# A change to a kernel

A Trainium2 kernel in raw Bass. Each change is traced through the code before it is run; then its result is given, and at the end why.

## The inputs

From the reference program:

~~~python
D_MODEL = 1024
BATCH = 1
SEQ = 512
DEPTH = 1
DEC_BATCH = 8
DEC_SEQ = 4
PAST_LEN = 4096
PAGE_SIZE = 128
MIX_WIDTH = D_MODEL
POOL_WIDTH = MIX_WIDTH // 2
POOL_WINDOWS = (2, 4, 8, 16)
POOL_GROUPS = len(POOL_WINDOWS)
POOL_GROUP_DIM = POOL_WIDTH // POOL_GROUPS
POOL_BUF = max(POOL_WINDOWS) - 1
SGU_WIDTH = MIX_WIDTH - POOL_WIDTH
SGU_HEADS = 4
SGU_HEAD_DIM = SGU_WIDTH // SGU_HEADS
CHUNK = 128
IN_WIDTH = POOL_WIDTH + 2 * SGU_WIDTH
N_EXPERTS = 32
TOP_K = 4
D_FF = D_MODEL
SWIGLU_LIMIT = 7.0
SWIGLU_ALPHA = 1.702
MOE_BLOCK = 128
PLE_DIM = 256
RMS_EPS = 1e-6
LN_EPS = 1e-5
kernel_name = "hybrid_pool_sgu_moe_decoder_step"
_drawn_inputs = setup_inputs
def setup_inputs(seed: int = 0) -> dict:
    key = jax.random.key(seed)
    ks = jax.random.split(key, 32)
    f32 = jnp.float32
    nrm = lambda k, shape, scale: jax.random.normal(k, shape, f32) * scale
    return {
        "x_prompt": nrm(ks[0], (BATCH, SEQ, D_MODEL), 1.0),
        "x_sample": nrm(ks[1], (DEC_BATCH, DEC_SEQ, D_MODEL), 1.0),
        "state_pool": nrm(ks[2], (DEPTH, DEC_BATCH, POOL_BUF, POOL_WIDTH), 1.0),
        "p_prompt": nrm(ks[3], (DEPTH, BATCH, SEQ, PLE_DIM), 1.0),
        "p_sample": nrm(ks[4], (DEPTH, DEC_BATCH, DEC_SEQ, PLE_DIM), 1.0),
        "norm_mix": 1.0 + nrm(ks[5], (DEPTH, D_MODEL), 0.01),
        "w_in": nrm(ks[6], (DEPTH, D_MODEL, IN_WIDTH), D_MODEL ** -0.5),
        "w_pool": nrm(ks[7], (DEPTH, POOL_GROUPS, POOL_GROUP_DIM, POOL_GROUP_DIM), POOL_GROUP_DIM ** -0.5),
        "pool_scale": 1.0 + nrm(ks[8], (DEPTH, POOL_GROUPS, POOL_GROUP_DIM), 0.1),
        "sgu_ln_g": 1.0 + nrm(ks[9], (DEPTH, SGU_HEADS, SGU_HEAD_DIM), 0.01),
        "sgu_ln_b": nrm(ks[10], (DEPTH, SGU_HEADS, SGU_HEAD_DIM), 0.01),
        "sgu_w": nrm(ks[11], (DEPTH, SGU_HEADS, CHUNK, CHUNK), CHUNK ** -0.5),
        "sgu_b": 1.0 + nrm(ks[12], (DEPTH, SGU_HEADS, CHUNK), 0.1),
        "w_out": nrm(ks[13], (DEPTH, MIX_WIDTH, D_MODEL), MIX_WIDTH ** -0.5),
        "norm_ffn": 1.0 + nrm(ks[14], (DEPTH, D_MODEL), 0.01),
        "w_router": nrm(ks[15], (DEPTH, D_MODEL, N_EXPERTS), D_MODEL ** -0.5),
        "b_router": nrm(ks[16], (DEPTH, N_EXPERTS), 0.01),
        "w_up": nrm(ks[17], (DEPTH, N_EXPERTS, D_MODEL, 2 * D_FF), D_MODEL ** -0.5),
        "b_up": nrm(ks[18], (DEPTH, N_EXPERTS, 2 * D_FF), 0.01),
        "w_down": nrm(ks[19], (DEPTH, N_EXPERTS, D_FF, D_MODEL), D_FF ** -0.5),
        "b_down": nrm(ks[20], (DEPTH, N_EXPERTS, D_MODEL), 0.01),
        "w_ple_gate": nrm(ks[21], (DEPTH, D_MODEL, D_MODEL), D_MODEL ** -0.5),
        "w_ple_proj": nrm(ks[22], (DEPTH, PLE_DIM, D_MODEL), PLE_DIM ** -0.5),
        "norm_final": 1.0 + nrm(ks[23], (D_MODEL,), 0.01),
    }
def setup_inputs(seed=0):
    import zlib
    import numpy as np
    out = dict(_drawn_inputs(seed))
    spreads = {}
    factors = {'sgu_ln_g': 19.588,
     'sgu_ln_b': 65.024,
     'b_up': 8.0,
     'b_down': 59.875,
     'norm_final': 194.799,
     'norm_mix': 2.748,
     'norm_ffn': 10.959,
     'b_router': 8.0}
    for name, (base, spread) in spreads.items():
        noise = np.random.default_rng([zlib.crc32(name.encode()), seed]).standard_normal(out[name].shape)
        drawn = base * np.exp(spread * noise) if base else spread * noise
        out[name] = __import__('jax').numpy.asarray(drawn.astype(out[name].dtype))
    for name, factor in factors.items():
        out[name] = (out[name] * factor).astype(out[name].dtype)
    return out
~~~

## The kernel

This version passes the check below. Parts that the changes do not touch are left out, as marked.

~~~python
from contextlib import ExitStack
import concourse.bass as bass
from concourse import mybir
F32 = mybir.dt.float32
F32R = mybir.dt.float32r
I32 = mybir.dt.int32
U32 = mybir.dt.uint32
ALU = mybir.AluOpType
ACT = mybir.ActivationFunctionType
AX = mybir.AxisListType
P = 128
RING = 6
SPLIT = 3
UP_CHUNKS = 8
# ... lines 15 to 18 left out
def build(nc, x_prompt, x_sample, state_pool, p_prompt, p_sample, norm_mix, w_in, w_pool, pool_scale,
# ... lines 20 to 22 left out
    SEQ, D = x_prompt.shape[1:]
    DB, DS = x_sample.shape[:2]
    NS = DB * DS
    T = SEQ + NS
    TT = SEQ // P + 1
    LAST = TT - 1
    NT = [P] * LAST + [NS]
    PW = state_pool.shape[3]
    PB = state_pool.shape[2]
    G = PW // P
    WINDOWS = (2, 4, 8, 16)
    KD = D // P
    IN = w_in.shape[2]
    SG = (IN - PW) // 2
    E = w_router.shape[2]
    FF = w_down.shape[2]
    TOPK = 4
# ... lines 40 to 45 left out
    EXT = LEAD + SEQ + DB * SB
# ... lines 47 to 49 left out
    y4_dram = nc.dram_tensor("expert_rows", [T * TOPK, D], F32, kind="Internal").ap()
# ... lines 51 to 53 left out
    with ctx:
        def sb(name, shape, dt=F32, scope=ctx):
            return scope.enter_context(nc.sbuf_tensor(name, shape, dt))
        def sem(name):
            return ctx.enter_context(nc.semaphore(name))
# ... lines 59 to 67 left out
        over_pos = sb("over_pos", [P, TT, TOPK])
# ... lines 69 to 78 left out
        with ExitStack() as s:
            xTh = sb("xTh", [P, KD, T], F32R, scope=s)
        with ExitStack() as s:
            bias_hl = sb("bias_hl", [P, 2 * FF + D], F32R, scope=s)
# ... lines 83 to 88 left out
        with ExitStack() as s:
            ple1 = sb("ple1", [P, D], scope=s)
# ... lines 91 to 99 stand in the diff
            gate = sb("gate", [P, 2, D], scope=s)
# ... lines 101 to 104 left out
        sb("rest_of_xT", [P, KD * TT * P - KP * D - TT * PD - KP * T - T])
        with ExitStack() as s:
# ... lines 107 to 112 stand in the diff
            w_u_lo = sb("w_u_lo", [P, KD, SG], F32R, scope=s)
        with ExitStack() as s:
# ... lines 115 to 122 left out
        with ExitStack() as s:
# ... lines 124 to 134 left out
            with ExitStack() as s2:
                v_sb = sb("v_sb", [P, TT, SG], scope=s2)
# ... lines 137 to 144 left out
            with ExitStack() as s2:
                w_pool_sb = sb("w_pool_sb", [P, G, P], scope=s2)
# ... lines 147 to 153 stand in the diff
            ln_b = sb("ln_b", [P, SG], scope=s)
            state_sb = sb("state_sb", [P, PW], scope=s)
# ... lines 156 to 179 left out
            ones = sb("ones", [P, P], scope=s)
            before = sb("before", [P, P], scope=s)
            logits = sb("logits", [P, TT, E], scope=s)
# ... lines 183 to 187 left out
            exp_sum = sb("exp_sum", [P, TT], scope=s)
# ... lines 189 to 195 stand in the diff
            over_from = sb("over_from", [P, E], scope=s)
        assert KP * D + TT * PD + KP * T + TT * TOPK * E >= TT * SG + 2 * EXT + 2 * T
        with ExitStack() as s:
            w_hi = sb("w_hi", [P, SPLIT, 2 * FF], F32R, scope=s)
            w_lo = sb("w_lo", [P, SPLIT, 2 * FF], F32R, scope=s)
# ... lines 201 to 211 left out
            oh_up = sb("oh_up", [P, P], F32R, scope=s)
# ... lines 213 to 227 left out
        w_z_hi = (w_z_hi0, w_z_hi1)
        w_z_halves = [slice(i * KD // 2, (i + 1) * KD // 2) for i in range(2)]
# ... lines 230 to 232 left out
        YB = 2
# ... lines 234 to 243 stand in the diff
        for t in range(TT):
# ... lines 245 to 253 left out
        JOB = {name: n for n, (name, _) in enumerate(JOBS)}
        EMPTIED = {}
# ... lines 256 to 258 left out
        s_job = sem("job_filled")
        s_emptied = {"A": sem("job_emptied_act"), "V": sem("job_emptied_dve")}
        def bank(name, b=0):
            return ps[:, 2 * (JOB[name] % 4) + b, :]
        def banks(name):
            n = 2 * (JOB[name] % 4)
            return ps[:, n:n + 2, :]
        def job_free(pe, name):
            n = JOB[name]
            if n >= 4:
                old, who = JOBS[n - 4]
                pe.wait_ge(s_emptied[who], EMPTIED[old])
        def job_filled(eng, name):
            eng.wait_ge(s_job, JOB[name] + 1)
        ld = {n: sem("ld_" + n) for n in (
            "gain w_v w_z w_u small pool_w state sgu ln w_out gain2 router bias ple p gain_f w_out2 w_out3".split())}
        s_x = [sem(f"ld_x_{t}") for t in range(TT)]
        s_ident = sem("ident_made")
        s_const = sem("constants_made")
# ... lines 278 to 293 left out
        s_xrow = [sem(f"xn_rows_stored_{t}") for t in range(TT)]
        s_top = sem("tops")
        s_exp = sem("exps")
        s_mask = sem("masks")
# ... lines 298 to 300 left out
        s_out = sem("outputs_stored")
# ... lines 302 to 319 left out
        s_xhi = sem("xT_hi_ready")
        s_xlo = sem("xT_lo_ready")
        s_oh = sem("bias_picks_ready")
        s_glu = sem("glu_ready")
        s_lin = sem("lin_ready")
# ... lines 325 to 329 left out
        s_y = sem("y_rows_ready")
# ... lines 331 to 337 stand in the diff
        s_wul = sem("w_u_low_part")
# ... lines 339 to 354 left out
        gu = ps[:, 0:4, :].rearrange("p a b -> p (a b)")
# ... lines 356 to 410 left out
        def _(sp):
# ... lines 412 to 433 left out
            load(sgu_bias[:].rearrange("p h i -> p (h i)"), sgu_b.rearrange("a h i -> (a h i)").partition_broadcast(P), "small")
# ... lines 435 to 443 stand in the diff
            sp.wait_ge(s_job, JOB[("u", G - 1)] + 1)
            load(w_out_b[:, 0:KD // 4, :], w_out_v[:, 1, 0:KD // 4, :], "w_out2")
            load(w_out_b[:, KD // 4:, :], w_out_v[:, 1, KD // 4:, :], "w_out3")
            def raw_free(J, s):
                if isinstance(J, int):
                    sp.wait_ge(s_job, JOB[("u", G - 1) if s in (RING - 2, RING - 1) else ("out", LAST)] + 1)
# ... lines 450 to 454 left out
            def load_up(J, s, e, c):
                raw_free(J, s)
                sp.dma_start(raw[:, s % RING, :], up_dram[bass.ds(e * UP_CHUNKS + c, 1), :, :].rearrange(
                    "a p n -> p (a n)")).then_inc(ring[s % RING], 16)
# ... lines 459 to 470 left out
            sp.wait_ge(s_mix, 2 * G)
            sp.wait_ge(s_out, 16 * STORES)
            for t in range(TT):
                if t == LAST - 1:
                    sp.wait_ge(s_bias, 4)
# ... lines 476 to 484 stand in the diff
            with sp.Fori(0, E - 1) as J:
                step(J, J + 1, J)
            sp.wait_ge(s_route, 1)
# ... lines 488 to 519 left out
        def _(pool):
            chain = [0]
            def link(ins):
                chain[0] += 1
                ins.then_inc(s_pchain, 1)
                pool.wait_ge(s_pchain, chain[0])
# ... lines 526 to 552 left out
            pool.iota(expert_iota[:], pattern=[[1, E]], base=0, channel_multiplier=0,
                      allow_small_or_imprecise_dtypes=True).then_inc(s_const, 1)
            pool.iota(slot_iota[:], pattern=[[1, P]], base=0, channel_multiplier=0,
                      allow_small_or_imprecise_dtypes=True).then_inc(s_const, 1)
            pool.iota(block_iota[:], pattern=[[1, NBLK]], base=0, channel_multiplier=0,
                      allow_small_or_imprecise_dtypes=True).then_inc(s_const, 1)
            link(pool.iota(row_code[:], pattern=[[TOPK * P, TT], [1, TOPK]], base=-NO_ROW, channel_multiplier=TOPK,
# ... lines 560 to 571 stand in the diff
                                   ALU.pow).then_inc(s_lnr, 1)
            pool.wait_ge(s_lnr, TT)
            pool.wait_ge(s_ext0, 2)
            for g in range(G):
                job_emptied = EMPTIED[("z", g)]
                pool.wait_ge(s_emptied["A"], job_emptied)
                pool.wait_ge(s_emptied["V"], EMPTIED[("misc", 0)])
# ... lines 579 to 581 left out
                for i in range(g + 1):
# ... lines 583 to 585 left out
                    ins = pool.tensor_tensor(dst[:, lo:EXT], src[:, lo:EXT], src[:, lo - sh:EXT - sh], ALU.add)
# ... lines 587 to 644 left out
        def _(act):
            act.dma_start(gain[:], norm_mix[0].partition_broadcast(P)).then_inc(ld["gain"], 16)
            def square1(t):
                act.wait_ge(s_x[t], 16)
                if t == LAST:
                    act.wait_ge(s_resid0, 1)
# ... lines 651 to 675 stand in the diff
            act.wait_ge(s_emptied["V"], EMPTIED[("misc", 0)])
# ... lines 677 to 720 left out
            for t in range(TT):
# ... lines 722 to 727 left out
                act.activation(h2T[:, t % 2, :, :], banks(("h2T", t)).rearrange("p a (b n) -> p (a b) n", n=P),
                               ACT.Copy).then_inc(s_emptied["A"], 1)
            for t in range(3):
                p_transposed(t)
            def hi_part(J, s):
                wait_landed(act, J, s)
                wait_split_used(act, s_hused, J, s)
# ... lines 735 to 750 stand in the diff
            job_filled(act, name)
            act.activation(ple0[:], banks(name).rearrange("p a n -> p (a n)"), ACT.Copy).then_inc(s_emptied["A"], 1)
            job_filled(act, ("gatesT", 0))
            act.activation(gatesT[:], banks(("gatesT", 0)).rearrange("p a n -> p (a n)")[:, 0:T], ACT.Copy).then_inc(s_gthi, 1)
            def xT_high(u):
                act.wait_ge(s_xtp, u + 1)
                act.activation(xT_hi[:].rearrange("p k n -> p (k n)"), tp, ACT.Copy).then_inc(s_xhi, 1)
# ... lines 758 to 831 left out
        def _(pe):
            pe.wait_ge(s_ident, 1)
            def transposes(name, src):
# ... lines 835 to 837 left out
                mm.then_inc(s_job, 1)
# ... lines 839 to 848 stand in the diff
                job_free(pe, name)
                pe.wait_ge(s_wpart, 1)
                pe.wait_ge(ld["state"], 48)
# ... lines 852 to 866 left out
            for what, t in START:
# ... lines 868 to 872 left out
                elif what == "misc":
# ... lines 874 to 880 stand in the diff
                    for b in range(2):
                        half = slice(b * HT, (b + 1) * HT)
                        pe.matmul(bank(name, b)[:, 0:HT], w_hi_of(k)[:, cols], xTh[:, k, half], start=(k == 0), stop=False,
                                  skip_group_check=True)
# ... lines 885 to 892 stand in the diff
                                       stop=(k == KD - 1), skip_group_check=True)
# ... lines 894 to 902 stand in the diff
            for g in range(G):
                pe.transpose(bank(name)[0:PB, g * P:(g + 1) * P], ext[:, g, LEAD + SEQ - PB:LEAD + SEQ], ident[:])
            for g in range(G):
                mm = pe.transpose(bank(name, 1)[0:NS, g * P:(g + 1) * P], new_cols[:, g, :], ident[:])
            mm.then_inc(s_job, 1)
            pe.wait_ge(s_wuh, 1)
# ... lines 909 to 915 stand in the diff
                pe.matmul(bank(name), w_pool_sb[:, g, :], diff[:, 0:SEQ], start=True, stop=True)
                pe.matmul(bank(name, 1)[:, 0:NS], w_pool_sb[:, g, :], diff[:, SEQ:T], start=True, stop=True).then_inc(s_job, 1)
# ... lines 918 to 920 left out
                pe.wait_ge(s_emptied["V"], EMPTIED[("blockw", 0)])
                for t in range(LAST):
                    pe.matmul(bank(name)[:, t * P:(t + 1) * P], v_sb[:, t, g * P:(g + 1) * P], wsT[:, g, :], start=True, stop=True)
                pe.matmul(bank(name, 1)[:, 0:NS], v_sb[0:NS, LAST, g * P:(g + 1) * P], block_w[0:NS, g, :],
# ... lines 925 to 931 stand in the diff
                if half == 0:
                    job_free(pe, name)
                for b in range(2):
                    for k in range(w_z_halves[half].start, w_z_halves[half].stop):
# ... lines 936 to 943 left out
                        mm = pe.matmul(bank(name, b)[0:n, :], rows_k, w, start=(k == 0), stop=(k == KD - 1),
                                       skip_group_check=True)
# ... lines 946 to 973 left out
            h2_transposes(LAST)
# ... lines 975 to 996 stand in the diff
            for k in range(TOPK):
# ... lines 998 to 1001 left out
            mm.then_inc(s_job, 1)
# ... lines 1003 to 1020 left out
            def over_slots():
                for k in range(TOPK):
                    pe.wait_ge(s_picks, TOPK + k + 1)
                    for t in range(TT):
                        mm = pe.matmul(over_sum, picks[:, k, t, :], over_rows[:, t, k, :],
                                       start=(k == 0 and t == 0), stop=(k == TOPK - 1 and t == LAST))
                mm.then_inc(s_overps, 1)
            def x_transposes(u):
# ... lines 1029 to 1031 left out
                elif u == 1:
                    pe.wait_ge(s_xlo, 1)
# ... lines 1034 to 1036 left out
            def a_transposes(u):
                pe.wait_ge(s_act, u + 1)
                pe.wait_ge(s_xlo, u + 2)
# ... lines 1040 to 1048 stand in the diff
                                           start=(fresh and xs == 0 and base == 0), stop=False, skip_group_check=True)
                mm.then_inc(s_hused, 1)
            def lo_products(J, s, out, parts, last):
                wait_lo(pe, J, s)
                for k, (xh, xl, base, width) in enumerate(parts):
                    for c in range(0, width, 512):
# ... lines 1055 to 1075 stand in the diff
                hi_products(J, s, *dn_args(c), fresh=(c == 0))
# ... lines 1077 to 1083 left out
            def step(J, has_dn=True):
                up_start(J + 1)
                for c in range(UP_CHUNKS):
                    up_hi(J, UP_CHUNKS + c, c)
                    if c > 0:
# ... lines 1089 to 1094 stand in the diff
                    if c == 0:
# ... lines 1096 to 1103 left out
            pe.wait_ge(s_emptied["A"], TOTAL["A"])
# ... lines 1105 to 1119 stand in the diff
                step(J)
# ... lines 1121 to 1173 left out
        def _(dve):
            chain = [0]
            def link(ins):
                chain[0] += 1
                ins.then_inc(s_chain, 1)
                dve.wait_ge(s_chain, chain[0])
            dve.wait_ge(s_ident, 1)
# ... lines 1181 to 1187 stand in the diff
                if t >= 2:
# ... lines 1189 to 1194 stand in the diff
                for h in range(G):
                    ins = dve.bn_stats(stats[0:n, h, :], v_sb[0:n, t, h * P:(h + 1) * P])
                link(ins)
                for h in range(G):
                    ins = dve.bn_aggr(mean_var[0:n, t, h, :], stats[0:n, h, :])
                link(ins)
                dve.tensor_scalar(ln_var[0:n, t, :], mean_var[0:n, t, :, 1], LN_EPS, None, ALU.add).then_inc(s_lnv, 1)
# ... lines 1202 to 1230 left out
            def gating_out(g):
# ... lines 1232 to 1238 left out
                dve.tensor_tensor(gated[:, SEQ:].rearrange("p (b s) -> p b s", b=DB),
                                  bank(name, 1)[:, 0:NS].rearrange("p (b s) -> p b s", b=DB),
                                  sgu_bias[:, g:g + 1, 0:DS].to_broadcast([P, DB, DS]), ALU.add).then_inc(s_emptied["V"], 1)
                dve.wait_ge(s_emptied["V"], EMPTIED[name])
# ... lines 1243 to 1250 stand in the diff
            name = ("misc", 0)
            job_filled(dve, name)
# ... lines 1253 to 1259 left out
            dve.tensor_copy(scaleT[:], bank(name, 1)[:, G * n:G * n + G]).then_inc(s_emptied["V"], 1)
# ... lines 1261 to 1265 left out
            for h in range(G):
                few = bank(name)[0:NS, h * DS:(h + 1) * DS].rearrange("p (o s) -> p o s", o=1).to_broadcast([NS, DB, DS])
                ins = dve.tensor_tensor(block_w[0:NS, h, :].rearrange("p (b s) -> p b s", b=DB), few, same_seq[0:NS], ALU.mult)
            ins.then_inc(s_emptied["V"], 1)
            dve.wait_ge(s_const, 1 + G)
            link(dve.reciprocal(head_fix[:], head_fix[:]))
            for g, w in enumerate(WINDOWS):
# ... lines 1273 to 1282 stand in the diff
            dve.wait_ge(s_wuh, 1)
            dve.tensor_tensor(w_u_lo[:], w_u_sb[:], w_u_hi[:].bitcast(F32), ALU.subtract).then_inc(s_wul, 1)
            layernorm_stats(4)
            layernorm_apply(4)
            dve.wait_ge(ld["small"], 16)
# ... lines 1288 to 1293 left out
            def logits_top(t):
# ... lines 1295 to 1297 left out
                dve.scalar_tensor_tensor(out=logits[:, t, :], in0=bank(name)[:, 0:E], scalar=rstd2[:, t:t + 1], in1=b_router_sb[:],
                                         op0=ALU.mult, op1=ALU.add).then_inc(s_emptied["V"], 1)
                dve.wait_ge(s_emptied["V"], EMPTIED[name])
# ... lines 1301 to 1303 left out
                link(dve.tensor_copy(top_f[:, t, :], top_i[:, t, 0:TOPK]))
                link(dve.tensor_tensor(chosen[:, t, :, :],
# ... lines 1306 to 1318 stand in the diff
                for b in range(2):
                    x = resid[0:NT[i], i, b * 512:(b + 1) * 512]
                    ins = dve.tensor_tensor(x, x, bank(name, b)[0:NT[i], :], ALU.add)
                ins.then_inc(s_emptied["V"], 1)
# ... lines 1323 to 1331 left out
                if i == 2:
# ... lines 1333 to 1335 left out
                    dve.tensor_tensor(bias_hl[2 * E:3 * E, 2 * FF:], bias_raw[2 * E:3 * E, 2 * FF:],
                                      bias_hl[2 * E:3 * E, 2 * FF:].bitcast(F32), ALU.subtract).then_inc(s_bias, 1)
            logits_top(LAST)
            def lo_part(J, s):
                wait_split_used(dve, s_lused, J, s)
                wait_hi(dve, J, s)
                dve.tensor_tensor(w_lo[:, s % SPLIT, :], raw[:, s % RING, :], w_hi[:, s % SPLIT, :].bitcast(F32),
# ... lines 1343 to 1349 stand in the diff
                return a.rearrange("p t (o e) -> p t o e", o=1).to_broadcast([P, TT, TOPK, E])
            def pick_slots(k, at):
                dve.tensor_tensor(picks[:, k], slot_iota[:].rearrange("p (o n) -> p o n", o=1).to_broadcast([P, TT, P]),
                                  at[:, :, k:k + 1].to_broadcast([P, TT, P]), ALU.is_equal).then_inc(s_picks, 1)
# ... lines 1354 to 1363 left out
            dve.tensor_copy(count[:], bank(name)[:, 0:E]).then_inc(s_emptied["V"], 1)
# ... lines 1365 to 1378 left out
            for g in range(1, 3):
                ins = dve.tensor_copy(gates[:, :, g, :], gates[:, :, 0, :])
            ins.then_inc(s_gates, 1)
            dve.tensor_copy(block_expert[:, 0:E], expert_iota[:])
# ... lines 1383 to 1395 stand in the diff
                                             op0=ALU.is_ge, op1=ALU.add)
                link(dve.scalar_tensor_tensor(out=over[:], in0=count[:], scalar=float(m * P + 1), in1=over[:],
                                              op0=ALU.is_ge, op1=ALU.add))
            link(dve.tensor_tensor_scan(over_end[:], ones[:, 0:E], over[:], 0.0, ALU.mult, ALU.add))
            dve.tensor_copy(over_i[:], over_end[:, E - 1:E])
# ... lines 1401 to 1406 stand in the diff
            link(dve.tensor_tensor(over_block[:], over_block[:], over_depth[:], ALU.add))
            link(dve.tensor_tensor(over_hits[:],
                                   block_iota[:, 0:OVER + 2].rearrange("p (o a b) -> p o a b", o=1, a=1).to_broadcast(
                                       [P, TT, TOPK, OVER + 2]),
# ... lines 1411 to 1416 stand in the diff
                moe["n"] += 1
                ins.then_inc(s_chain, 1)
# ... lines 1419 to 1443 left out
            def activation(u):
                dve.wait_ge(s_gs, u + 1)
                dve.wait_ge(s_lin, u + 1)
                dve.scalar_tensor_tensor(out=lin[:], in0=lin[:], scalar=1.0, in1=glu[:], op0=ALU.add,
                                         op1=ALU.mult).then_inc(s_act, 1)
# ... lines 1449 to 1469 left out
                                   ALU.is_le))
# ... lines 1471 to 1482 stand in the diff
            dve.wait_ge(s_overps, 1)
# ... lines 1484 to 1588 left out
~~~

## The check

Each version is built for the chip and then run in the instruction-level simulator with its race detector on. The run must end, and the outputs must be finite and agree with the reference within bounds. A version can fail by a data race, a semaphore race, a deadlock, NaN or inf, wrong values, a read of memory that it has not written, or a refusal by the build. The simulator fills memory that was never written with NaN and refuses most reads of bytes that still belong to an earlier tile.

## Change 1, to the kernel above

~~~diff
--- before.py
+++ after.py
@@ -91,9 +91,7 @@
         x_rows = sb("x_rows", [P, D])
         gates = sb("gates", [P, TT, 4, E])
         with ExitStack() as s:
-            xT = sb("xT", [P, KD, TT * P], scope=s)
-        with ExitStack() as s:
-            xTl = sb("xTl", [P, KD, TT * P], F32R, scope=s)
+            xTl = sb("xTl", [P, KD, T], F32R, scope=s)
         with ExitStack() as s:
             bias_raw = sb("bias_raw", [P, 2 * FF + D], scope=s)
         with ExitStack() as s:
@@ -107,6 +105,10 @@
             w_v_sb = sb("w_v_sb", [P, KD, SG], scope=s)
             w_z_sb = sb("w_z_sb", [P, KD, PW], scope=s)
             w_u_sb = sb("w_u_sb", [P, KD, SG], scope=s)
+        with ExitStack() as s:
+            w_v_lo = sb("w_v_lo", [P, KD, SG], F32R, scope=s)
+            sb("w_z_kept", [P, KD, PW], scope=s)
+            w_v_hi = sb("w_v_hi", [P, KD, SG], F32R, scope=s)
         with ExitStack() as s:
             w_u_hi = sb("w_u_hi", [P, KD, SG], F32R, scope=s)
             w_z_lo = sb("w_z_lo", [P, KD, PW], F32R, scope=s)
@@ -147,7 +149,9 @@
                 sgu_w_sb = sb("sgu_w_sb", [P, G, P], scope=s2)
                 wsT = sb("wsT", [P, G, P], scope=s2)
                 sgu_bias = sb("sgu_bias", [P, G, P], scope=s2)
-            sb("unused", [P, 2 * TT * TOPK * E], scope=s)
+            ones_r = sb("ones_r", [P, P], F32R, scope=s)
+            before_r = sb("before_r", [P, P], F32R, scope=s)
+            sb("unused", [P, 2 * TT * TOPK * E - 2 * P], scope=s)
             chosen = sb("chosen", [P, TT, TOPK, E], scope=s)
             sb("rest_of_sgu_weights", [P, 4 * G * P - 3 * TT * TOPK * E], scope=s)
             ln_g = sb("ln_g", [P, SG], scope=s)
@@ -189,7 +193,9 @@
             exp_rcp = sb("exp_rcp", [P, TT], scope=s)
             expert_iota = sb("expert_iota", [P, E], scope=s)
             row_code = sb("row_code", [P, TT, TOPK], scope=s)
-            mask = sb("mask", [P, TT, E], scope=s)
+            mask0 = sb("mask", [P, 1 + TT, E], F32R, scope=s)
+            mask = mask0[:, 1:]
+            two = sb("two", [P, 2, E], scope=s)
             count = sb("count", [P, E], scope=s)
             over = sb("over", [P, E], scope=s)
             over_end = sb("over_end", [P, E], scope=s)
@@ -234,10 +240,10 @@
         YK = (yk0, yk1)
         ple = [ple0[:], ple1[:]] + [ple_rest[:, t] for t in range(TT - 2)]
         ps = ctx.enter_context(nc.psum_tensor("ps", [P, 8, 512], F32))
-        START = [("xT", 0), ("v", 0), ("xT", 1), ("xT", 2), ("v", 1), ("xT", 3), ("xT", 4), ("v", 2), ("misc", 0), ("v", 3),
+        START = [("xT", 0), ("xT", 1), ("v", 0), ("xT", 2), ("v", 1), ("xT", 3), ("v", 2), ("xT", 4), ("misc", 0), ("v", 3),
                  ("blockw", 0), ("v", 4)]
         assert TT == 5
-        JOBS = [(name, "A" if name[0] in ("xT", "v") else "V") for name in START]
+        JOBS = [(name, "A" if name[0] == "v" else "V") for name in START]
         JOBS += [(("z", g), "A") for g in range(G)] + [(("newpool", 0), "A")]
         for g in range(G):
             JOBS += [(("u", g), "A"), (("pool", g), "V"), (("gating", g), "V")]
@@ -331,7 +337,8 @@
         s_scat = sem("y_rows_stored")
         s_xzero = sem("x_rows_zeroed")
         s_xh = sem("xT_high_parts")
-        s_xl = sem("xT_low_parts")
+        s_wvh = sem("w_v_high_parts")
+        s_wvl = sem("w_v_low_parts")
         s_wzh = sem("w_z_high_parts")
         s_wzl = sem("w_z_low_parts")
         s_wuh = sem("w_u_high_part")
@@ -435,9 +442,10 @@
             load(gain2[:], norm_ffn[0].partition_broadcast(P), "gain2")
             load(w_router_sb[:], w_router[0].rearrange("(k p) e -> p k e", p=P), "router")
             load(b_router_sb[:], b_router[0].partition_broadcast(P), "router")
+            sp.dma_start(new_pool_sample[0, :, 0:PB - DS, :], state_pool[0, :, DS:PB, :]).then_inc(s_out, 16)
+            sp.wait_ge(s_job, JOB[("v", LAST)] + 1)
             for k in range(0, KD, 4):
                 load(w_u_sb[:, k:k + 4, :], w_in_v[:, k:k + 4, PW:PW + SG], "w_u")
-            sp.dma_start(new_pool_sample[0, :, 0:PB - DS, :], state_pool[0, :, DS:PB, :]).then_inc(s_out, 16)
             w_out_v = w_out.rearrange("a (i k p) n -> p (a i) k n", p=P, k=KD // 2)
             sp.wait_ge(s_job, JOB[("z", G - 1)] + 1)
             load(w_out_a[:], w_out_v[:, 0], "w_out")
@@ -476,9 +484,12 @@
                     load(p_sb[:, 0:LAST, :], p_prompt[0, 0].rearrange("(t p) n -> p t n", p=P), "p")
                     load(p_sb[0:NS, LAST, :], p_sample.rearrange("a b s n -> (a b s) n"), "p")
                     load(w_proj_sb[:], w_ple_proj.rearrange("a (k p) n -> p (a k) n", p=P), "ple")
+                if t == LAST:
+                    load_up(0, 0, 0, 0)
+                    load_up(0, 1, 0, 1)
                 sp.wait_ge(s_xn, TT + t + 1)
                 sp.dma_start(xn_dram[t * P:t * P + NT[t], :], xn[0:NT[t], t % 2, :]).then_inc(s_xrow[t], 16)
-            for c in (*range(RING - 2), *range(RING, UP_CHUNKS)):
+            for c in (*range(2, RING - 2), *range(RING, UP_CHUNKS)):
                 if c == FIRST_GATHER:
                     sp.wait_ge(s_gather, 16)
                 load_up(0, c, 0, c)
@@ -560,12 +571,11 @@
                            allow_small_or_imprecise_dtypes=True))
             for rest in range(NS, P, NS):
                 link(pool.memset(row_code[rest:rest + NS, LAST, :], 0.0))
-            pool.memset(mask[:], 0.0).then_inc(s_const, 2)
             link(pool.iota(bias_row[:], pattern=[[0, 1]], base=0, channel_multiplier=1,
                            allow_small_or_imprecise_dtypes=True))
             link(pool.tensor_scalar(bias_row[E:2 * E, :], bias_row[E:2 * E, :], float(E), None, ALU.subtract))
             pool.tensor_scalar(bias_row[2 * E:P, :], bias_row[2 * E:P, :], 1000.0, None, ALU.add).then_inc(s_const, 1)
-            pool.wait_ge(s_const, 13)
+            pool.wait_ge(s_const, 11)
             for t in range(TT):
                 pool.wait_ge(s_lnv, t + 1)
                 pool.tensor_tensor(ln_rstd[0:NT[t], t, :], ln_var[0:NT[t], t, :], half_neg[0:NT[t], 0:G],
@@ -651,25 +661,36 @@
                 if t >= 1:
                     act.wait_ge(s_sq, t)
                 act.activation(junk[:], resid[:, t, :], ACT.Square, accum_out=sq1[:, t:t + 1]).then_inc(s_sq, 1)
+            def x_high(t):
+                job_filled(act, ("xT", t))
+                act.activation(xTh[:, :, t * P:t * P + NT[t]],
+                               banks(("xT", t)).rearrange("p a (b n) -> p (a b) n", n=P)[:, :, 0:NT[t]],
+                               ACT.Copy).then_inc(s_xh, 1)
+            def w_v_high(i):
+                act.wait_ge(ld["w_v"], 16 * i + 16)
+                act.activation(w_v_hi[:, w_z_halves[i], :], w_v_sb[:, w_z_halves[i], :], ACT.Copy).then_inc(s_wvh, 1)
+            def v_out(t):
+                job_filled(act, ("v", t))
+                act.activation(v_sb[0:NT[t], t, :], bank(("v", t))[0:NT[t], :], ACT.Gelu).then_inc(s_emptied["A"], 1)
             square1(0)
-            for what, t in START:
-                if what == "xT":
-                    job_filled(act, ("xT", t))
-                    act.activation(xT[:, :, t * P:(t + 1) * P],
-                                   banks(("xT", t)).rearrange("p a (b n) -> p (a b) n", n=P),
-                                   ACT.Copy).then_inc(s_emptied["A"], 1)
-                    for ts in {0: (1, 2, 3), 1: (4,)}.get(t, ()):
-                        square1(ts)
-                elif what == "v":
-                    job_filled(act, ("v", t))
-                    act.activation(v_sb[0:NT[t], t, :], bank(("v", t))[0:NT[t], :], ACT.Gelu).then_inc(s_emptied["A"], 1)
-                if (what, t) == ("xT", LAST):
-                    act.wait_ge(ld["w_z"], 32)
-                    for i, ks in enumerate(w_z_halves):
-                        act.activation(w_z_hi[i][:], w_z_sb[:, ks, :], ACT.Copy).then_inc(s_wzh, 1)
-                    for i in range(TT):
-                        act.wait_ge(s_emptied["A"], EMPTIED[("xT", i)])
-                        act.activation(xTh[:, :, i * P:i * P + NT[i]], xT[:, :, i * P:i * P + NT[i]], ACT.Copy).then_inc(s_xh, 1)
+            square1(1)
+            x_high(0)
+            w_v_high(0)
+            square1(2)
+            w_v_high(1)
+            x_high(1)
+            square1(3)
+            x_high(2)
+            square1(4)
+            v_out(0)
+            x_high(3)
+            v_out(1)
+            x_high(4)
+            act.wait_ge(ld["w_z"], 32)
+            for i, ks in enumerate(w_z_halves):
+                act.activation(w_z_hi[i][:], w_z_sb[:, ks, :], ACT.Copy).then_inc(s_wzh, 1)
+            for t in range(2, TT):
+                v_out(t)
             act.wait_ge(ld["w_u"], 32)
             act.activation(w_u_hi[:], w_u_sb[:], ACT.Copy).then_inc(s_wuh, 1)
             act.wait_ge(s_ext0, 2)
@@ -735,16 +756,15 @@
                 if not (isinstance(J, int) and STEP_CHUNKS * J + s < SPLIT):
                     wait_lo(act, J, s - SPLIT)
                 act.activation(w_hi[:, s % SPLIT, :], raw[:, s % RING, :], ACT.Copy).then_inc(s_hi, 1)
-            for t in range(TT):
-                act.wait_ge(s_xrow[t], 16)
-            act.wait_ge(s_job, JOB[("logits", LAST)] + 1)
             for t in range(3, TT):
                 p_transposed(t)
-            hi_part(0, 0)
             for t in range(TT):
                 act.wait_ge(s_top, t + 1)
                 act.activation(exps[:, t, :], top8[:, t, 0:TOPK], ACT.Exp, bias=neg_max[:, t:t + 1],
                                accum_out=exp_sum[:, t:t + 1]).then_inc(s_exp, 1)
+            for t in range(TT):
+                act.wait_ge(s_xrow[t], 16)
+            hi_part(0, 0)
             hi_part(0, 1)
             hi_part(0, 2)
             name = ("ple", 0)
@@ -839,10 +859,20 @@
             def project_v(t):
                 name = ("v", t)
                 job_free(pe, name)
-                pe.wait_ge(s_emptied["A"], EMPTIED[("xT", t)])
-                pe.wait_ge(ld["w_v"], 32)
+                pe.wait_ge(s_xh, t + 1)
+                cols = slice(t * P, t * P + NT[t])
+                n = NT[t]
+                for i, ks in enumerate(w_z_halves):
+                    pe.wait_ge(s_wvh, i + 1)
+                    for k in range(ks.start, ks.stop):
+                        pe.matmul(bank(name)[0:n, :], xTh[:, k, cols], w_v_hi[:, k, :], start=(k == 0), stop=False)
+                pe.wait_ge(s_emptied["V"], EMPTIED[("xT", t)])
                 for k in range(KD):
-                    mm = pe.matmul(bank(name), xT[:, k, t * P:(t + 1) * P], w_v_sb[:, k, :], start=(k == 0), stop=(k == KD - 1))
+                    pe.matmul(bank(name)[0:n, :], xTl[:, k, cols], w_v_hi[:, k, :], start=False, stop=False)
+                for i, ks in enumerate(w_z_halves):
+                    pe.wait_ge(s_wvl, i + 1)
+                    for k in range(ks.start, ks.stop):
+                        mm = pe.matmul(bank(name)[0:n, :], xTh[:, k, cols], w_v_lo[:, k, :], start=False, stop=(k == KD - 1))
                 mm.then_inc(s_job, 1)
             def misc():
                 name = ("misc", 0)
@@ -874,7 +904,7 @@
                     misc()
                 else:
                     block_weights()
-            def project(name, w_hi_of, w_lo, g, x_low):
+            def project(name, w_hi_of, w_lo, g):
                 job_free(pe, name)
                 cols = slice(g * P, (g + 1) * P)
                 for k in range(KD):
@@ -885,8 +915,6 @@
                         pe.matmul(bank(name, b)[:, 0:HT], w_lo[:, k, cols], xTh[:, k, half], start=False, stop=False,
                                   skip_group_check=True)
                 for k in range(KD):
-                    if x_low:
-                        pe.wait_ge(s_xl, k + 1)
                     for b in range(2):
                         half = slice(b * HT, (b + 1) * HT)
                         mm = pe.matmul(bank(name, b)[:, 0:HT], w_hi_of(k)[:, cols], xTl[:, k, half], start=False,
@@ -894,9 +922,9 @@
                 mm.then_inc(s_job, 1)
             pe.wait_ge(s_wzh, 2)
             pe.wait_ge(s_wzl, 2)
-            pe.wait_ge(s_xh, TT)
+            pe.wait_ge(s_emptied["V"], EMPTIED[("xT", LAST)])
             for g in range(G):
-                project(("z", g), lambda k: w_z_hi[k // (KD // 2)][:, k % (KD // 2)], w_z_lo, g, x_low=(g == 0))
+                project(("z", g), lambda k: w_z_hi[k // (KD // 2)][:, k % (KD // 2)], w_z_lo, g)
             name = ("newpool", 0)
             job_free(pe, name)
             pe.wait_ge(s_emptied["A"], EMPTIED[("z", G - 1)])
@@ -909,7 +937,7 @@
             pe.wait_ge(s_wul, 1)
             pe.wait_ge(ld["pool_w"], 16)
             for g in range(G):
-                project(("u", g), lambda k: w_u_hi[:, k], w_u_lo, g, x_low=False)
+                project(("u", g), lambda k: w_u_hi[:, k], w_u_lo, g)
                 name = ("pool", g)
                 job_free(pe, name)
                 pe.wait_ge(s_diff, g + 1)
@@ -925,7 +953,7 @@
                           start=True, stop=True).then_inc(s_job, 1)
             pe.wait_ge(ld["w_out"], 16)
             pe.wait_ge(ld["router"], 32)
-            pe.wait_ge(s_const, 13)
+            pe.wait_ge(s_const, 11)
             def out_half(i, half):
                 name = ("out", i)
                 n = NT[i]
@@ -975,22 +1003,24 @@
             for t in range(3):
                 p_transposes(t)
             router(LAST)
+            rank = ("rank", 0)
+            count_of = ("count", 0)
+            rk = bank(rank)[:, 0:TT * E]
+            job_free(pe, rank)
+            pe.wait_ge(s_mask, LAST)
+            for back in range(1, LAST + 1):
+                n = TT - back if back > 1 else TT
+                pe.matmul(rk[:, (TT - n) * E:], ones_r[:], mask0[:, TT - n + 1 - back:TT + 1 - back, :].rearrange("p t e -> p (t e)"),
+                          start=(back == 1), stop=False, skip_group_check=True)
+            pe.matmul(rk[:, 0:LAST * E], before_r[:], mask[:, 0:LAST, :].rearrange("p t e -> p (t e)"), start=False, stop=False,
+                      skip_group_check=True)
             for t in range(3, TT):
                 p_transposes(t)
-            name = ("rank", 0)
-            job_free(pe, name)
             pe.wait_ge(s_mask, TT)
-            rk = bank(name)[:, 0:TT * E]
-            pe.matmul(rk, before[:], mask[:].rearrange("p t e -> p (t e)"), start=True, stop=False)
-            for t in range(LAST):
-                n = LAST - t
-                mm = pe.matmul(rk[:, (t + 1) * E:].rearrange("p (t e) -> p t e", e=E), ones[:],
-                          mask[:, t:t + 1, :].to_broadcast([P, n, E]), start=False, stop=(t == LAST - 1))
-            mm.then_inc(s_job, 1)
-            name = ("count", 0)
-            job_free(pe, name)
+            pe.matmul(rk[:, LAST * E:], before_r[0:NS, :], mask[0:NS, LAST, :], start=False, stop=True, skip_group_check=True).then_inc(s_job, 1)
+            job_free(pe, count_of)
             for t in range(TT):
-                mm = pe.matmul(bank(name)[:, 0:E], ones[:], mask[:, t, :], start=(t == 0), stop=(t == LAST))
+                mm = pe.matmul(bank(count_of)[:, 0:E], ones_r[0:NT[t], :], mask[0:NT[t], t, :], start=(t == 0), stop=(t == LAST))
             mm.then_inc(s_job, 1)
             name = ("slots", 0)
             job_free(pe, name)
@@ -1040,9 +1070,11 @@
                 for k in range(KD):
                     mm = pe.transpose(tp[:, k * P:(k + 1) * P], lin[:, k * P:(k + 1) * P], ident[:])
                 mm.then_inc(s_atp, 1)
-            def hi_products(J, s, out, parts, fresh=False):
+            def hi_products(J, s, out, parts, fresh=False, late_low=False):
                 wait_hi(pe, J, s)
                 for xs in (0, 1):
+                    if xs == 1 and late_low:
+                        pe.wait_ge(s_xlo, 1)
                     for xh, xl, base, width in parts:
                         for c in range(0, width, 512):
                             mm = pe.matmul(out[:, c:c + 512], (xh, xl)[xs], w_hi[:, s % SPLIT, base + c:base + c + 512],
@@ -1055,21 +1087,22 @@
                         mm = pe.matmul(out[:, c:c + 512], xh, w_lo[:, s % SPLIT, base + c:base + c + 512],
                                        start=False, stop=last and k == len(parts) - 1, skip_group_check=True)
                 mm.then_inc(s_lused, 1)
+            def up_bias(u):
+                pe.wait_ge(s_oh, u + 1)
+                for c in range(0, 2 * FF, 512):
+                    pe.matmul(gu[:, c:c + 512], oh_up[:], bias_hl[:, c:c + 512], start=True, stop=False, skip_group_check=True)
             def up_start(u):
                 pe.wait_ge(s_xhi, u + 1)
                 pe.wait_ge(s_xlo, u + 1)
-                pe.wait_ge(s_oh, u + 1)
-                if not (isinstance(u, int) and u == 0):
-                    pe.wait_ge(s_lin, u)
-                    pe.wait_ge(s_glu, u)
-                for c in range(0, 2 * FF, 512):
-                    pe.matmul(gu[:, c:c + 512], oh_up[:], bias_hl[:, c:c + 512], start=True, stop=False, skip_group_check=True)
+                pe.wait_ge(s_lin, u)
+                pe.wait_ge(s_glu, u)
+                up_bias(u)
             def up_args(c):
                 return gu, [(xT_hi[:, c, :], xT_lo[:, c, :], 0, 2 * FF)]
             def dn_args(c):
                 return dn, [(aT_hi[:, 2 * c + j, :], aT_lo[:, 2 * c + j, :], j * D, D) for j in range(2)]
-            def up_hi(J, s, c):
-                hi_products(J, s, *up_args(c))
+            def up_hi(J, s, c, late_low=False):
+                hi_products(J, s, *up_args(c), late_low=late_low)
             def up_lo(J, s, c):
                 lo_products(J, s, *up_args(c), c == UP_CHUNKS - 1)
             def dn_hi(J, s, c):
@@ -1089,6 +1122,8 @@
                         up_lo(J, UP_CHUNKS + c - 1, c - 1)
                     elif has_dn:
                         dn_lo(J, UP_CHUNKS - 1, DN_CHUNKS - 1)
+                    else:
+                        over_slots()
                     if c == 1:
                         a_transposes(J)
                 for c in range(DN_CHUNKS):
@@ -1105,15 +1140,15 @@
             pe.wait_ge(s_emptied["V"], EMPTIED[("slots", 0)])
             x_transposes(0)
             pe.wait_ge(s_emptied["V"], TOTAL["V"])
-            up_start(0)
+            up_bias(0)
+            pe.wait_ge(s_xhi, 1)
             for c in range(UP_CHUNKS):
-                up_hi(0, c, c)
+                up_hi(0, c, c, late_low=(c == 0))
                 if c > 0:
                     up_lo(0, c - 1, c - 1)
                 if c == UP_CHUNKS - 2:
                     x_transposes(1)
             up_lo(0, UP_CHUNKS - 1, UP_CHUNKS - 1)
-            over_slots()
             step(0, has_dn=False)
             step(1)
             with pe.Fori(2, E - 1) as J:
@@ -1181,7 +1216,7 @@
             link(dve.tensor_copy(rep[0:DS, :].rearrange("p (b s) -> p b s", b=DB),
                                  ident[0:DS, 0:DS].rearrange("p (o s) -> p o s", o=1).to_broadcast([DS, DB, DS])))
             dve.wait_ge(ld["gain"], 16)
-            for t in range(TT):
+            def norm1(t):
                 dve.wait_ge(s_sq, t + 1)
                 dve.tensor_scalar(var1[:, t:t + 1], sq1[:, t:t + 1], 1.0 / D, NORM_EPS, ALU.mult, ALU.add).then_inc(s_var, 1)
                 dve.wait_ge(s_rstd, t + 1)
@@ -1189,6 +1224,26 @@
                     job_filled(dve, ("xT", t - 2))
                 dve.scalar_tensor_tensor(out=xn[:, t % 2, :], in0=resid[:, t, :], scalar=rstd1[:, t:t + 1], in1=gain[:],
                                          op0=ALU.mult, op1=ALU.mult).then_inc(s_xn, 1)
+            def x_low(t):
+                dve.wait_ge(s_xh, t + 1)
+                cols = slice(t * P, t * P + NT[t])
+                ins = dve.tensor_tensor(xTl[:, :, cols], banks(("xT", t)).rearrange("p a (b n) -> p (a b) n", n=P)[:, :, 0:NT[t]],
+                                        xTh[:, :, cols].bitcast(F32), ALU.subtract)
+                ins.then_inc(s_emptied["V"], 1)
+            def w_v_low(i):
+                dve.wait_ge(s_wvh, i + 1)
+                ks = w_z_halves[i]
+                dve.tensor_tensor(w_v_lo[:, ks, :], w_v_sb[:, ks, :], w_v_hi[:, ks, :].bitcast(F32), ALU.subtract).then_inc(s_wvl, 1)
+            norm1(0)
+            norm1(1)
+            x_low(0)
+            norm1(2)
+            w_v_low(0)
+            w_v_low(1)
+            x_low(1)
+            norm1(3)
+            x_low(2)
+            norm1(4)
             def layernorm_stats(t):
                 n = NT[t]
                 dve.wait_ge(s_emptied["A"], EMPTIED[("v", t)])
@@ -1243,8 +1298,10 @@
                 dve.wait_ge(s_emptied["A"], EMPTIED[("u", g)])
                 dve.tensor_tensor(uT[:, g, :], gated[:], uT[:, g, :], ALU.mult).then_inc(s_mix, 1)
             dve.wait_ge(ld["ln"], 32)
+            x_low(3)
             layernorm_stats(0)
             layernorm_apply(0)
+            x_low(4)
             for i, ks in enumerate(w_z_halves):
                 dve.wait_ge(s_wzh, i + 1)
                 dve.tensor_tensor(w_z_lo[:, ks, :], w_z_sb[:, ks, :], w_z_hi[i][:].bitcast(F32), ALU.subtract).then_inc(s_wzl, 1)
@@ -1273,10 +1330,6 @@
                 ins = dve.tensor_scalar(head_fix[:, g, :], head_fix[:, g, :], float(w), None, ALU.mult)
             link(ins)
             layernorm_stats(2)
-            job_filled(dve, ("v", LAST))
-            dve.wait_ge(s_xh, TT)
-            for k in range(KD):
-                dve.tensor_tensor(xTl[:, k, 0:T], xT[:, k, 0:T], xTh[:, k, :].bitcast(F32), ALU.subtract).then_inc(s_xl, 1)
             layernorm_apply(2)
             layernorm_stats(3)
             layernorm_apply(3)
@@ -1306,13 +1359,17 @@
                                        expert_iota[:].rearrange("p (o e) -> p o e", o=1).to_broadcast([P, TOPK, E]),
                                        top_f[:, t, :].rearrange("p (k o) -> p k o", o=1).to_broadcast([P, TOPK, E]),
                                        ALU.is_equal))
-                dve.tensor_reduce(mask[0:NT[t], t, :], chosen[0:NT[t], t, :, :].rearrange("p k e -> p e k"), AX.X,
-                                  ALU.add).then_inc(s_mask, 1)
+                n = NT[t]
+                link(dve.tensor_tensor(two[0:n], chosen[0:n, t, 0:2, :], chosen[0:n, t, 2:4, :], ALU.add))
+                dve.tensor_tensor(mask[0:n, t, :], two[0:n, 0, :], two[0:n, 1, :], ALU.add).then_inc(s_mask, 1)
             dve.wait_ge(ld["gain2"], 16)
-            dve.wait_ge(s_const, 13)
+            dve.wait_ge(s_const, 11)
             dve.wait_ge(ld["router"], 32)
             dve.tensor_tensor(w_router_sb[:], w_router_sb[:], gain2T[:].rearrange("p (k o) -> p k o", o=1).to_broadcast([P, KD, E]),
                               ALU.mult).then_inc(s_wr, 1)
+            dve.tensor_copy(ones_r[:], ones[:])
+            dve.tensor_copy(before_r[:], before[:])
+            dve.tensor_tensor(mask0[:, 0, :], ones[:, 0:E], ones[:, 0:E], ALU.subtract)
             for i in range(TT):
                 name = ("out", i)
                 job_filled(dve, name)
@@ -1343,7 +1400,6 @@
                                   ALU.subtract).then_inc(s_lo, 1)
             link(dve.tensor_tensor(chosen_row[:], chosen[:],
                                    row_code[:].rearrange("p t (k o) -> p t k o", o=1).to_broadcast([P, TT, TOPK, E]), ALU.mult))
-            lo_part(0, 0)
             def by_choice(a):
                 return a.rearrange("p t (k o) -> p t k o", o=1)
             def per_expert(a):
@@ -1383,13 +1439,15 @@
             link(dve.tensor_copy(cur_expert[:], expert_iota[:, 0:1]))
             dve.tensor_scalar(oh_up[:], bias_row[:, 0:1].to_broadcast([P, P]), cur_expert[:, 0:1], None,
                               ALU.is_equal).then_inc(s_oh, 1)
-            lo_part(0, 1)
+            lo_part(0, 0)
             dve.wait_ge(s_gthi, 1)
             dve.tensor_tensor(gatesT[E:2 * E, :], banks(("gatesT", 0))[E:2 * E].rearrange("p a n -> p (a n)")[:, 0:T],
                               gatesT[E:2 * E, :].bitcast(F32), ALU.subtract).then_inc(s_emptied["V"], 1)
             dve.wait_ge(s_xhi, 1)
             dve.tensor_tensor(xT_lo[:].rearrange("p k n -> p (k n)"), tp, xT_hi[:].rearrange("p k n -> p (k n)").bitcast(F32),
                               ALU.subtract).then_inc(s_xlo, 1)
+            lo_part(0, 1)
+            lo_part(0, 2)
             for m in range(2, TT):
                 if m > 2:
                     dve.scalar_tensor_tensor(out=over_depth[:], in0=pos[:], scalar=float(m * P), in1=over_depth[:],
@@ -1401,6 +1459,7 @@
             dve.scalar_tensor_tensor(out=over_pos[:], in0=over_depth[:], scalar=float(-P), in1=pos[:], op0=ALU.mult, op1=ALU.add)
             link(dve.tensor_tensor(over_from[:], over_end[:], over[:], ALU.subtract))
             dve.tensor_scalar(over_pos[:], over_pos[:], float(P), None, ALU.subtract)
+            lo_part(0, 3)
             link(dve.tensor_tensor(route_tmp[:], chosen[:],
                                    over_from[:].rearrange("p (o a e) -> p o a e", o=1, a=1).to_broadcast([P, TT, TOPK, E]), ALU.mult))
             link(dve.tensor_reduce(over_block[:], route_tmp[:], AX.X, ALU.add))
@@ -1411,6 +1470,7 @@
                                    by_choice(over_block[:]).to_broadcast([P, TT, TOPK, OVER + 2]), ALU.is_equal))
             link(dve.tensor_tensor(over_rows[:], over_hits[:], by_choice(row_code[:]).to_broadcast([P, TT, TOPK, OVER + 2]),
                                    ALU.mult))
+            lo_part(0, 4)
             LINKS = 1
             moe = {"base": 0, "n": 0}
             def mlink(ins):
@@ -1471,12 +1531,13 @@
             mlink(dve.tensor_reduce(block_expert[:, E:], over_cmp, AX.X, ALU.add))
             dve.tensor_copy(block_expert_i[:], block_expert[:]).then_inc(s_route, 1)
             dve.wait_ge(s_route, 1)
-            lo_part(0, 2)
-            lo_part(0, 3)
-            for k in range(TOPK):
-                pick_slots(k, over_pos)
-            for s in range(4, UP_CHUNKS):
-                lo_part(0, s)
+            lo_part(0, 5)
+            pick_slots(0, over_pos)
+            lo_part(0, 6)
+            pick_slots(1, over_pos)
+            pick_slots(2, over_pos)
+            lo_part(0, 7)
+            pick_slots(3, over_pos)
             clamps(0, UP_CHUNKS)
             bias_picks(1)
             xT_low(1)
~~~

### Trace

1. Hunks in order.
- SBUF: `xT` goes and `xTl` becomes [P, KD, T]. A new overlay holds `w_v_lo`, `w_z_kept`, `w_v_hi`. `ones_r` and `before_r` take 256 columns of `unused`. `mask0` is [P, 6, E] F32R with `mask` as its tail. `two` is new.
- Jobs: START is reordered, and the xT jobs are now emptied by "V".
- Semaphores: `s_xl` goes, `s_wvh` and `s_wvl` appear, and the `s_const` target falls from 13 to 11.
- SP: the `w_u` load waits for job ("v", LAST). `load_up` of chunks 0 and 1 moves before the last xn store.
- Pool: the mask memset goes.
- ACT: the start phase is written out by hand, and `hi_part(0, 0)` moves after the exps.
- PE: `project_v` becomes three split products, `project` loses `x_low`, rank and count use F32R, `late_low` and `up_bias` appear, and `over_slots` moves into `step(0)`.
- DVE: `norm1`, `x_low`, `w_v_low`, the two-step mask sum, and moved `lo_part` and `pick_slots` calls.

2. `xTl` takes 8*544 = 4352 words, while the reservation `KD * TT * P` is 5120, so it fits. The hi/lo split used to be formed after `xT` was complete. Now ACT copies a PSUM pair into `xTh`, and DVE subtracts into `xTl` after `dve.wait_ge(s_xh, t + 1)`. That wait also keeps the ACT and DVE reads of those banks apart. Whether `junk` or another early buffer shares bytes with `xTh` rests on left-out lines.

3. Weight overlay. Each array is KD*SG*4 = 16 KiB. `w_v_lo` lies on `w_v_sb`, `w_z_kept` on `w_z_sb`, and `w_v_hi` on `w_u_sb`. `w_v_low(i)` subtracts element by element at the same addresses after `s_wvh` reaches i+1, which closes ACT's read. Does the `w_u` load overwrite `w_v_hi` too soon? SP has `sp.wait_ge(s_job, JOB[("v", LAST)] + 1)`, after the last v product. `w_u_hi`, over `w_v_lo`, is written after `ld["w_u"]` and therefore after the same job.

4. Job order: xT0=0, xT1=1, v0=2, xT2=3, v1=4, xT3=5, v2=6, xT4=7, misc=8, v3=9, blockw=10, v4=11. First trips: ACT runs square 0 and 1, then x_high(0). DVE runs norm1(0), norm1(1), x_low(0), norm1(2), then both w_v_low calls. PE v0 needs `s_xh` 1, V 1, and `s_wvl` 2, all of which are reachable. PE then does xT2. ACT's x_high(2) and square1(4) follow, so norm1(4) can run. v1 (job 4) needs xT0's V=1, and xT3 (job 5) needs V=2. v2 needs v0's A=1, and xT4 needs V=3. At the end misc needs v1's A=2, blockw needs v2's A=3, and v4 needs xT4's V=5, given by `x_low(4)`. DVE empties xT0 to xT4 before misc, matching V counts 1 to 6. No cycle appears.

5. `w_v` semaphore. The old PE line was `pe.wait_ge(ld["w_v"], 32)`, so two DMAs of 16 each raise one semaphore. The new ACT line is `act.wait_ge(ld["w_v"], 16 * i + 16)`, that is 16 for half 0 and 32 for half 1. Can the first wait be met by the wrong increments? The Trainium skill's DMA page states that each DMA climbs to 16 in pieces from engines finishing independently, and that two in flight on one semaphore can satisfy an intermediate 16 before the first has landed. For example, 12 from the first DMA and 4 from the second meet it. Issue order on SP does not cure that. The `w_v` load lines are left out, so a wait between the two DMAs cannot be excluded. The printed `w_u` loop issues its two halves back to back, however, and nothing printed orders the `w_v` pair.

6. The printed neighbours wait for whole totals: `ld["w_z"]` 32 even before half 0, `ld["w_u"]` 32, `ld["router"]` 32, `ld["state"]` 48. Parts of `w_out` needed separately use `w_out`, `w_out2` and `w_out3`. The new wait at 16 stands apart. If it passes early, ACT reads `w_v_sb` half 0 while the DMA writes it.

7. `s_const`: the removed memset gave 2, and 13 - 2 = 11 at all printed waits. `mask0[:, 0, :]` is written by subtraction, giving zeros. Rows NS.. of `mask[:, LAST]` are now unwritten. Rank reads `mask[0:NS, LAST, :]` and count reads `[0:NT[t]]`, so the printed readers stay inside.

8. Rank slices. back=1: n=5, mask0[0:5], output tiles 0..4. back=2: n=3, mask0[1:4], output 2..4. back=3: mask0[1:3]. back=4: mask0[1:2]. These are the previous-tile sums. `before_r` adds tiles 0..3 and then tile 4 with K=32. `s_mask` LAST suffices for the first group. Only back=1 has start set, so later writes accumulate.

9. `ones_r` and `before_r` lie on `w_pool_sb` columns 0..255. DVE writes them after the gating work, whose jobs follow the pool products on PE; the call line is left out. PE's `s_mask` wait follows them through DVE's queue. K=32 F32R operands start at partition 0 and have matching sizes.

10. MoE start. `up_bias(0)` waits for `s_oh`, after the `TOTAL` waits free banks 0..3. The low products of chunk 0 wait for `s_xlo` 1. Can `lo_part(0, 3)` on DVE block forever? It needs up_lo(0,0), which needs the first low part, `s_xlo` and the next high part; these all precede it. `over_slots` now follows up_start(1), which needs `xT_low(1)`; that printed call precedes `dve.wait_ge(s_overps, 1)`. The bytes under `w_lo` slot 2 against routing scratch depend on left-out allocations.

11. `hi_part(0, 0)` lost its wait on ("logits", LAST), but `s_top` TT implies that job through DVE. `s_xrow` is still awaited. Chunks 0 and 1 loaded early still pass `raw_free`, which waits for ("out", LAST).

12. Weighing: the start schedule, mask layout and rank sums hold. The one printed defect, and an early one, is the wait for 16 on a semaphore fed by two `w_v` DMAs. It would be reported as a semaphore race, ahead of any effect on values. The remaining doubt is the left-out load lines and whether the detector models partial completions. The forecast is a semaphore race.

Verdict before the run: it fails with a semaphore race (chance of passing: 38 in 100).

### Result

The version passed the check.

## Why change 1 passed

A near version produced NaN or inf:

~~~text
NonfiniteError: expert_rows has 262144 nan elements, 100%
~~~

From that version to this one:

~~~diff
--- before.py
+++ after.py
@@ -194,5 +194,6 @@
             expert_iota = sb("expert_iota", [P, E], scope=s)
             row_code = sb("row_code", [P, TT, TOPK], scope=s)
-            mask = sb("mask", [P, TT, E], F32R, scope=s)
+            mask0 = sb("mask", [P, 1 + TT, E], F32R, scope=s)
+            mask = mask0[:, 1:]
             two = sb("two", [P, 2, E], scope=s)
             count = sb("count", [P, E], scope=s)
@@ -1008,11 +1009,10 @@
             job_free(pe, rank)
             pe.wait_ge(s_mask, LAST)
-            pe.matmul(rk[:, 0:LAST * E], before_r[:], mask[:, 0:LAST, :].rearrange("p t e -> p (t e)"), start=True, stop=False,
+            for back in range(1, LAST + 1):
+                n = TT - back if back > 1 else TT
+                pe.matmul(rk[:, (TT - n) * E:], ones_r[:], mask0[:, TT - n + 1 - back:TT + 1 - back, :].rearrange("p t e -> p (t e)"),
+                          start=(back == 1), stop=False, skip_group_check=True)
+            pe.matmul(rk[:, 0:LAST * E], before_r[:], mask[:, 0:LAST, :].rearrange("p t e -> p (t e)"), start=False, stop=False,
                       skip_group_check=True)
-            pe.matmul(rk[:, LAST * E:], ones_r[:], mask[:, LAST - 1, :], start=True, stop=False, skip_group_check=True)
-            for t in range(LAST - 1):
-                n = LAST - t
-                pe.matmul(rk[:, (t + 1) * E:].rearrange("p (t e) -> p t e", e=E), ones_r[:],
-                          mask[:, t:t + 1, :].to_broadcast([P, n, E]), start=False, stop=False, skip_group_check=True)
             for t in range(3, TT):
                 p_transposes(t)
@@ -1370,4 +1370,5 @@
             dve.tensor_copy(ones_r[:], ones[:])
             dve.tensor_copy(before_r[:], before[:])
+            dve.tensor_tensor(mask0[:, 0, :], ones[:, 0:E], ones[:, 0:E], ALU.subtract)
             for i in range(TT):
                 name = ("out", i)
~~~

The change could most easily have broken in the regrouped rank sum, where several products share one PSUM bank. It holds because `start=(back == 1)` sets start once, on a product with n = 5 that covers all 160 columns of `rk`. That width needs a zero block for tile 0, which `mask0[:, 0, :]` supplies through `ones - ones`. The later products, n = 3, 2, 1 and both `before_r` products, only add.

The near version set `start=True` twice in that bank: on `rk[:, 0:LAST * E]`, then on `rk[:, LAST * E:]`. The deciding rule is from the Trainium skill's PSUM page: a start clears the written bits of the whole 2 KiB bank in the quadrants written, not only its own columns. The t = 0 product, over tiles 1 to 4, then overwrote tiles 1 to 3, so their `before_r` part was lost. Tile 0 was not written again, and tile 4 summed correctly.

The ranks stayed finite but wrong. Likely several tokens then got one slot, and some rows of `expert_rows` were never stored. 262144 is 256 x 1024, the size of 256 rows, while the tensor has T * TOPK = 2176 rows, so the 100% cannot mean the whole tensor. The message names only the DRAM tensor, so the path from rank to row is inferred. By the same page a chip would lose the sums too (not run).

The trace in hindsight. Steps 5 and 12 went wrong together. They took `act.wait_ge(ld["w_v"], 16 * i + 16)` as a race on the assumption that both `w_v` DMAs are in flight together. Step 5 used the printed `w_u` loop as evidence for a different load, although it admitted that an ordering wait could not be excluded, and step 12 then called the wait a printed defect and forecast a semaphore race. The skill's warning on shared DMA semaphores is sound, but it needs that overlap. The printed lines supported a doubt, not a verdict, and the simulator's pass does not settle the wait on a chip.

Step 6 added no evidence: neighbours that wait for totals do not show that a partial wait races.

Step 8 counted every product correctly (n = 5, 3, 2, 1) and noted the single start. It did not say why a second start would destroy sums in other columns, and step 12 did not name this as the riskiest place. The job counts in step 4 recount correctly, though v3, which waits for xT3's V = 4, was not listed.

To carry over. When an accumulation in one PSUM bank is split or regrouped, list every `start=True` in that bank in issue order and check that no later one clears columns whose sum is still open. A wait for 16 on a semaphore shared by two DMAs is not a proven race unless the second DMA's increment is shown to be ordered neither after the wait nor after the first DMA's increments; that alone does not prove it.
